# A change to a kernel

A Trainium2 kernel in Tile. Each change is traced through the code before it is run; then its result is given, and at the end why.

## The inputs

From the reference program:

~~~python
D_MODEL = 1024
BATCH = 1
SEQ = 1024
DEPTH = 2
CONV_WIDTH = D_MODEL // 2
CONV_KSIZE = 31
RWKV_WIDTH = D_MODEL // 2
RWKV_HEAD = 64
RWKV_HEADS = RWKV_WIDTH // RWKV_HEAD
W_LORA = 64
A_LORA = 32
RWKV_IN = 3 * RWKV_WIDTH + 2 * (W_LORA + A_LORA)
EVEN_COLS = 3 * CONV_WIDTH + RWKV_IN + RWKV_WIDTH
GLA_HEADS = 4
GLA_DK = D_MODEL // 2
GLA_DV = D_MODEL
GLA_HK = GLA_DK // GLA_HEADS
GLA_HV = GLA_DV // GLA_HEADS
GLA_RANK = 16
GLA_TAU = 16.0
GLA_CHUNK = 64
ODD_COLS = 2 * GLA_DK + 2 * GLA_DV + 2 * GLA_RANK
DEEPNORM_ALPHA = (2 * DEPTH) ** 0.25
DEEPNORM_BETA = (8 * DEPTH) ** -0.25
LN_EPS = 1e-5
RWKV_GN_EPS = 64e-5
RMS_EPS = 1e-6
kernel_name = "hybrid_conv_rwkv7_gla_deepnorm_encoder"
_first_inputs = setup_inputs
_narrow_inputs = setup_inputs
~~~

The reference program's inputs, by name, type and shape:

~~~text
x: float32 [1, 1024, 1024]
l0_w_in: float32 [1024, 3776]
l0_conv_w: float32 [31, 512]
l0_conv_b: float32 [512]
l0_conv_ln_g: float32 [512]
l0_conv_ln_b: float32 [512]
l0_mu_shift: float32 [1728]
l0_w0: float32 [2, 512]
l0_w_up: float32 [2, 64, 512]
l0_a0: float32 [2, 512]
l0_a_up: float32 [2, 32, 512]
l0_k_k: float32 [512]
l0_k_a: float32 [512]
l0_r_k: float32 [8, 64]
l0_gn_g: float32 [512]
l0_gn_b: float32 [512]
l0_w_out: float32 [1024, 1024]
l0_ln_g: float32 [1024]
l0_ln_b: float32 [1024]
l1_w_in: float32 [1024, 3104]
l1_g_up: float32 [2, 16, 512]
l1_g_bias: float32 [2, 512]
l1_norm_g: float32 [1024]
l1_w_out: float32 [1024, 1024]
l1_ln_g: float32 [1024]
l1_ln_b: float32 [1024]
~~~

## The kernel

This version passes the check below. Parts that the changes do not touch are left out, as marked.

~~~python
import math
import numpy as np
import concourse.bass as bass
import concourse.tile as tile
from concourse import mybir
F32 = mybir.dt.float32
F32R = mybir.dt.float32r
U32 = mybir.dt.uint32
AF = mybir.ActivationFunctionType
ALU = mybir.AluOpType
PSUM = bass.MemoryType.PSUM
DRAM = bass.MemoryType.DRAM
P = 128
T = 1024
D = 1024
KT = D // P
CW = 512
NT = CW // P
KS = 31
HALO = KS // 2
ROWS = [slice(0, 64), slice(64, 128)]
LN_EPS = 1e-5
GN_EPS = 64e-5
RMS_EPS = 1e-6
ALPHA = 4.0 ** 0.25
CD = 0.5 * math.exp(-0.5)
L = 64
SLOTS = 7
SLOTS_X = 4
NCH = T // L
ZR = 96
V_MU = 0
V_MUL = 12
V_CB = 14
V_CG = 18
V_CLB = 22
V_KK = 26
V_KA = 30
V_RK = 34
V_GG = 38
V_GB = 42
V_NG = 46
V_CWT = 54
V_N = V_CWT + 4 * KS
C_ID = 0
C_MS = 128
C_IND = 256
C_SC = 384
C_KM = 896
C_YM = 960
C_N = 1088
D_SG = 0
D_ML = 512
D_MU = 640
D_N = 768
GH = 4
HV = 256
RANK = 16
R2 = 2 * RANK
GR = 3 * R2 + 2
def prog(tc, I, out, dbg=None):
    nc = tc.nc
    V, SP = nc.vector, nc.sync
    E = {"dbg": dbg}
    cp = tc.alloc_tile_pool(name="const", bufs=1, reuse_waits="tile")
    dp = tc.alloc_tile_pool(name="scratch", bufs=1, space=DRAM)
    cst = cp.tile([P, C_N], F32, name="cst")
    vec = cp.tile([P, V_N], F32, name="vec")
    eps = cp.tile([P, 4], F32, name="eps")
# ... lines 70 to 73 left out
    E["dts"] = cp.tile([P, 2, NT, NCH], F32, name="dts")
    E["ab"] = dp.tile([NCH, P, 2, NT, L, 2], F32, name="abd")
    E["kr"] = dp.tile([NCH, P, 2, NT, 2, L], F32, name="krd")
    E["vt"] = dp.tile([2, T, CW], F32, name="vtd")
    E["bv"] = dp.tile([P, NT, T], F32, name="bvd")
    E["ga"] = dp.tile([P, NT, T], F32, name="gad")
    E["gb"] = dp.tile([P, NT, T], F32, name="gbd")
    E["y"] = dp.tile([NCH, P, 2, NT, L], F32, name="yd")
    E["cv"] = dp.tile([P, NT, T], F32, name="cvd")
    E["xa"] = dp.tile([T, D], F32, name="xad")
    E["x1"] = dp.tile([T, D], F32, name="x1d")
    E["v1"] = dp.tile([P, KT, HV], F32, name="v1d")
    xp = tc.alloc_tile_pool(name="x", bufs=1, side="right", reuse_waits="tile")
    fp = tc.alloc_tile_pool(name="fps", bufs=2, space=PSUM, side="right", reuse_waits="tile")
    fp2 = tc.alloc_tile_pool(name="fps2", bufs=2, space=PSUM, side="right", reuse_waits="tile")
    cvp = tc.alloc_tile_pool(name="conv", bufs=1, side="right", reuse_waits="tile")
    gate = phase_a(tc, I, E, xp, [fp, fp2], cvp)
    if dbg is not None and "stopA" in dbg:
        for n in ("kr", "bk", "vt", "bv", "dts"):
            if n in dbg:
                SP.dma_start(dbg[n], E[n])
    delta = Delta(tc, E, I["zero"], fp)
    bz = tc.alloc_tile_pool(name="bz", bufs=2, reuse_waits="tile")
    delta.solve(bz, 0)
    gate(FIRST)
    pw = tc.alloc_tile_pool(name="m0a", bufs=1, reuse_waits="tile")
    half = lambda h: Out(tc, E, I["wo0"][:, 0:NT, h * 512:h * 512 + 512], pw, "owa", 2)
    first = half(0)
    conv_norm(tc, E, lambda n: cvp.tile([P, NT, 2 * P], F32, name="c", tag=("up", "cv")[n % 2]))
# ... lines 103 to 112 left out
    with tc.high_priority():
        for n in range(EAGER):
            conv.tile(0, n, nc.vector)
    rest = list(range(EAGER, 2 * KT))
    def fill(m):
        for n in rest[:m]:
            conv.tile(n // KT, n % KT)
        del rest[:m]
    def between(s):
        if s in INV:
            delta.invert(INV[s], bz)
        fill(PER[s] if s < len(PER) else 0)
# ... lines 125 to 141 left out
    cp.release()
def mm3(nc, ps, lhs, rhs, first, last):
    (lh, ll), (rh, rl) = lhs, rhs
    nc.tensor.matmul(ps, lhsT=lh, rhs=rh, start=first, stop=False)
    nc.tensor.matmul(ps, lhsT=lh, rhs=rl, start=False, stop=False)
    nc.tensor.matmul(ps, lhsT=ll, rhs=rh, start=False, stop=last)
HEADS = [(4 + t, t, 8 + t) for t in range(NT)]
CONV = [(12 + t, 16 + t) for t in range(NT)]
GATES = [(20 + j,) for j in range(2 * NT)]
EARLY = [CONV[0], HEADS[0], CONV[1], HEADS[1], CONV[2], HEADS[2], CONV[3], HEADS[3]]
LATE = GATES
FIRST = 3
EAGER = 4
JFP = 8
INV = {0: 2, 2: 3}
PER = (0,2,2,2,2,2,2,1)
SHARE = 704
def phase_a(tc, I, E, xp, pools, cvp):
    nc = tc.nc
    PE, V, A, G, SP = nc.tensor, nc.vector, nc.scalar, nc.gpsimd, nc.sync
    ST = nc.sync
    cst, vec, ident = E["cst"], E["vec"], E["ident"]
    xh = xp.tile([P, KT, T], F32R, name="xh")
    xl = xp.tile([P, KT, T], F32R, name="xl")
    def load_w(src, m):
        res = []
        s3 = src.rearrange("p (k m) -> p k m", m=m)
        for k in range(0, KT, 4):
            w = xp.tile([P, 4, P], F32, name="w", tag="w", bufs=2)
            wh = xp.tile([P, 4, P], F32R, name="wh", tag="wh", bufs=4)
            wl = xp.tile([P, 4, P], F32R, name="wl", tag="wl", bufs=4)
            SP.dma_start(w[:, :, :m], s3[:, k:k + 4])
            split(nc, wh[:, :, :m], wl[:, :, :m], w[:, :, :m], nc.gpsimd if k else nc.vector)
            res.append((wh, wl))
        return res, m
    todo = [(I["w0l"][d], ZR) for d in range(2)]
    for j in EARLY + LATE:
        todo += [(I["w0"][i], P) for i in j]
    ahead = []
    def fetch():
        if todo:
            ahead.append(load_w(*todo.pop(0)))
    def project():
        ws, m = ahead.pop(0)
        pools.append(pools.pop(0))
        res = [pools[0].tile([P, 512], F32, name="ps", tag="ps") for h in range(2)]
        for k4, (wh, wl) in enumerate(ws):
            for h in range(2):
                for k in range(4):
                    xx = [x_[:, 4 * k4 + k, hs[h]] for x_ in (xh, xl)]
                    mm3(nc, res[h][:m], (wh[:, k, :m], wl[:, k, :m]), xx, 4 * k4 + k == 0, 4 * k4 + k == KT - 1)
        fetch()
        return res
    hs = [slice(0, 512), slice(512, 1024)]
    def conv(t):
        pss = project()
        up = cvp.tile([P, T + 2 * HALO], F32, name="up", tag="up")
        V.memset(up[:, 0:HALO], 0.0)
        V.memset(up[:, HALO + T:], 0.0)
        for h in range(2):
            A.activation(up[:, HALO + h * 512:HALO + h * 512 + 512], pss[h], AF.Tanh, scale=0.5)
        pss = project()
        for h in range(2):
            u = up[:, HALO + h * 512:HALO + h * 512 + 512]
            V.scalar_tensor_tensor(u, u, 1.0, pss[h], ALU.add, ALU.mult)
        return t, up
    def taps(t, up):
        w = lambda i: vec[:, V_CWT + t * KS + i:V_CWT + t * KS + i + 1]
        cv = cvp.tile([P, T], F32, name="cv", tag="cv")
        V.tensor_scalar(cv, up[:, 0:T], w(0), vec[:, V_CB + t:V_CB + t + 1], ALU.mult, ALU.add)
        for i in range(1, KS):
            V.scalar_tensor_tensor(cv, up[:, i:i + T], w(i), cv, ALU.mult, ALU.add)
        ST.dma_start(E["cv"][:, t], cv)
    with (
        tc.tile_pool(name="a1", bufs=1, reuse_waits="tile") as p1,
        tc.tile_pool(name="a2", bufs=2, reuse_waits="tile") as p2,
        tc.tile_pool(name="atr", bufs=4, space=PSUM, reuse_waits="tile") as pt,
    ):
        fetch()
        for k in range(KT):
            xs = p1.tile([P, T], F32, name="xs", tag=("zk", "zr", "zv", "kk")[k % 4], bufs=2)
# ... lines 223 to 229 left out
        uwh = p1.tile([P, 2, CW], F32R, name="uwh")
        uwl = p1.tile([P, CW], F32R, name="uwl")
        uah = p1.tile([P, CW], F32R, name="uah")
        ual = p1.tile([P, CW], F32R, name="ual")
        us = p1.tile([P, 2, CW], F32, name="us", tag="zk", bufs=2)
# ... lines 235 to 238 left out
        us = p1.tile([P, CW], F32, name="us", tag="zr", bufs=2)
        SP.dma_start(us, I["aup"])
        split(nc, uah, ual, us)
        omu = p1.tile([P, 14], F32, name="omu")
        hmu = p1.tile([P, 14], F32, name="hmu")
        ka2 = p1.tile([P, 4], F32, name="ka2")
        oka2 = p1.tile([P, 4], F32, name="oka2")
        rk2 = p1.tile([P, NT], F32, name="rk2")
        one = p1.tile([P, P], F32R, name="one")
# ... lines 248 to 252 left out
        wa = p1.tile([P, 2, 2, NT], F32, name="wa")
# ... lines 254 to 257 left out
        def by_head(src, name):
            hi = p2.tile([P, 512], F32R, name="hh", tag="ta")
            lo = p2.tile([P, 512], F32R, name="hl", tag="b")
            split(nc, hi, lo, src, G)
            ps = pt.tile([P, 512], F32, name=name, tag="pt")
            PE.matmul(ps, lhsT=one, rhs=hi, start=True, stop=False)
            PE.matmul(ps, lhsT=one, rhs=lo, start=False, stop=True)
            return ps
        def shifted(pss, m, col, dst):
            z = p2.tile([P, T + 2], F32, name="z", tag="z")
            V.memset(z[:m, 0:1], 0.0)
            V.memset(z[:m, T + 1:T + 2], 0.0)
            for h in range(2):
                A.copy(z[:m, 1 + h * 512:513 + h * 512], pss[h][:m])
            A.activation(dst, z[:m, 1:T + 1], AF.Copy, scale=omu[:m, col:col + 1])
            sm = p2.tile([P, T], F32, name="sm", tag="sm", bufs=1)
            G.tensor_tensor(sm[:m], z[:m, 0:T], z[:m, 2:T + 2], ALU.add)
            V.scalar_tensor_tensor(dst, sm[:m], hmu[:m, col:col + 1], dst, ALU.mult, ALU.add)
        low = [p1.tile([P, T], F32R, name=f"low{d}") for d in range(2)]
        loa = p1.tile([P, T], F32R, name="loa")
        for d in range(2):
            pss = project()
            lo = p2.tile([ZR, T], F32, name="lo", tag="kms", bufs=2)
            shifted(pss, ZR, V_MUL + d, lo)
            A.activation(lo[0:64], lo[0:64], AF.Tanh)
            hi = low[d][0:64] if d == 0 else p2.tile([64, T], F32R, name="hi", tag="sm", bufs=1)
# ... lines 284 to 287 left out
            ah = p2.tile([ZR, T], F32R, name="ah", tag="kms", bufs=2)
# ... lines 289 to 291 left out
        def heads(t):
            zs = []
            for j, nm in ((4, "k"), (0, "r"), (8, "v")):
                pss = project()
                z = p1.tile([P, T], F32, name="z" + nm, tag="z" + nm, bufs=2)
                shifted(pss, P, V_MU + j + t, z)
                zs.append(z)
                if nm == "k":
                    kk = p1.tile([P, T], F32, name="kk", tag="kk", bufs=2)
# ... lines 301 to 307 left out
                if nm == "v":
                    zr = p2.tile([P, T], F32, name="zr", tag="kms", bufs=2)
                    G.tensor_copy(zr, z[:, ::-1])
                    for d, zd in enumerate((z, zr)):
                        dst = E["vt"][d].rearrange("(n p) (e q c) -> p n e q c", p=P, e=2, c=64)
                        for h in range(2):
                            ps = pt.tile([P, 4, P], F32, name="pvt", tag="pt")
                            for n in range(4):
                                PE.transpose(ps[:, n, :], zd[:, (4 * h + n) * P:(4 * h + n + 1) * P], ident)
                            vt = p2.tile([P, 4, 2, 64], F32, name="vt", tag="vt")
# ... lines 318 to 321 left out
            kms = p2.tile([P, T], F32, name="kms", tag="kms", bufs=2)
            c3 = lambda ap: ap.rearrange("p (n i) -> p n i", i=L)
            for d in range(2):
                rev = (lambda ap: ap) if d == 0 else (lambda ap: ap[:, ::-1])
                for h in range(2):
                    tk = hs[h] if d == 0 else hs[1 - h]
                    nn = slice(8 * h, 8 * h + 8)
                    b = p2.tile([P, 512], F32, name="b", tag="b")
                    ta = p2.tile([P, 512], F32, name="ta", tag="ta")
# ... lines 331 to 335 left out
                    ):
                        ps = pt.tile([P, 512], F32, name="plo", tag="pt")
# ... lines 338 to 342 left out
                    e = p2.tile([P, 8, L + 1], F32, name="e", tag="e")
# ... lines 344 to 347 left out
                    km = p2.tile([P, 512], F32, name="km", tag="km") if d else kms[:, tk]
                    A.activation(km, ta, AF.Identity, scale=ka2[:, t:t + 1], bias=oka2[:, t:t + 1])
                    G.tensor_tensor(km, km, rev(k[:, tk]), ALU.mult)
                    ab = p2.tile([P, 8, L, 2], F32, name="ab", tag="ab", bufs=1)
                    kr = p2.tile([P, 8, 2, L], F32, name="kr", tag="kr", bufs=1)
# ... lines 353 to 362 left out
        def bonus(t, kms, r, v):
            G.tensor_tensor(kms, kms, r, ALU.mult)
            A.activation(kms, kms, AF.Copy, scale=rk2[:, t:t + 1])
            for h in range(2):
                ps = by_head(kms[:, hs[h]], "pbo")
                V.tensor_tensor(v[:, hs[h]], v[:, hs[h]], ps, ALU.mult)
            A.activation(v, v, AF.Identity, bias=vec[:, V_GB + t:V_GB + t + 1])
            ST.dma_start(E["bv"][:, t], v)
        def gate(j):
            dst = E["gb" if j >= NT else "ga"]
            pss = project()
            for h in range(2):
                g = cvp.tile([P, 512], F32, name="g", tag="g", bufs=2)
                A.activation(g, pss[h], AF.Silu if j >= NT else AF.Copy)
                ST.dma_start(dst[:, j % NT, hs[h]], g)
# ... lines 378 to 392 left out
class Delta:
    def __init__(self, tc, E, zero, fp):
        self.tc, self.E, self.zero, self.fp = tc, E, zero, fp
        pool = lambda **kw: tc.alloc_tile_pool(reuse_waits="tile", **kw)
        self.pi = pool(name="bi", bufs=1)
        self.pm = pool(name="bmm", bufs=2, space=PSUM)
        self.pools = [self.pm]
        self.batch, self.halves, self.spv, self.my = [], {}, {}, {}
    def close(self):
        for p in self.pools[::-1]:
            p.release()
    def solve(self, bz, b, now=True):
        self.batch.append(self.pi.tile([P, 4, 2, NT, L], F32, name=f"xa{b}"))
        for s in range(4 * b, 4 * b + 4):
            self.system(s, bz)
        if now:
            self.invert(b, bz)
    def system(self, s, bz):
        nc, E = self.tc.nc, self.E
        ab = bz.tile([P, 2, NT, L, 2], F32, name="ab1", tag="ab1", bufs=3)
        nc.sync.dma_start(ab, E["ab"][s])
        strict = E["cst"][:, C_MS:C_MS + 64].unsqueeze(1).broadcast_to([P, 2 * NT, L])
        ps = self.pm.tile([P, 2 * NT, L], F32, name="psa", tag="mm")
        for d in range(2):
            for t in range(NT):
                for e, rw in enumerate(ROWS):
                    nc.tensor.matmul(ps[ROWS[1 - e], d * NT + t], lhsT=ab[rw, d, t, :, 0], rhs=ab[rw, d, t, :, 1], start=True, stop=True)
        nc.vector.tensor_tensor(self.batch[s // 4][:, s % 4].rearrange("p d t i -> p (d t) i"), ps, strict, ALU.mult)
    def invert(self, bi, bz):
        nc = self.tc.nc
        V = nc.vector
        eng = nc.gpsimd if bi % 2 else V
        xa = self.batch[bi]
        z = bz.tile([P, 32, 32], F32, name="zi", tag="zi")
        xn = bz.tile([P, 32, 32], F32, name="xn", tag="xn")
# ... lines 428 to 433 left out
        for j in range(1, 31):
            tmp = bz.tile([P, 31 - j, j], F32, name="tmp", tag=f"tmp{bi % 2}")
# ... lines 436 to 445 left out
    def join(self, s):
        nc, pm = self.tc.nc, self.pm
        PE, A = nc.tensor, nc.scalar
        U = 2 * NT
# ... lines 450 to 452 left out
        ps = pool.tile([P, 2, U, 32], F32, name="pj", tag=tag)
# ... lines 454 to 464 left out
    def load(self, s):
        nc, E = self.tc.nc, self.E
        SP = nc.sync
        ab, kr, ls, rs = self.stacks[s % 2]
        f = lambda ap: ap.rearrange("p d t i -> p (d t) i")
        for e, rw in enumerate(ROWS):
            SP.dma_start(ab[rw, :, :, P - P * e:2 * P - P * e].rearrange("p d t c -> p (d t) c"),
                         E["ab"][s, rw].rearrange("p d t i w -> p (d t) (i w)"))
        for w in range(2):
            SP.dma_start(f(kr[:, :, :, 2 * w]), f(E["kr"][s, :, :, :, w]))
        copy = nc.scalar.copy if s < 2 else nc.gpsimd.tensor_copy
        for e, rw in enumerate(ROWS):
            copy(f(ls[rw, :, :, e, 64 - 64 * e:128 - 64 * e]), f(kr[rw, :, :, 0]))
            copy(f(rs[rw, :, :, e, 64:]), f(kr[rw, :, :, 2]))
    def operands(self, s):
        nc, E, pm = self.tc.nc, self.E, self.pm
        PE, V, A = nc.tensor, nc.vector, nc.scalar
# ... lines 482 to 484 left out
        kc = self.p2.tile([P, 2, NT, P], F32, name="kc", tag="kc", bufs=1)
        my = self.p2.tile([P, 2, NT, 2, P], F32, name="my", tag="my")
        self.my[s] = my
        causal = lambda r: cst[r, C_MS + 64:C_MS + 128].unsqueeze(1).broadcast_to([64, NT, 64])
        for d in range(2):
            ps = pm.tile([P, NT, P], F32, name="psb", tag="mm")
# ... lines 491 to 496 left out
            ps = pm.tile([P, NT, P], F32, name="psk", tag="mm")
# ... lines 498 to 501 left out
        for d in range(2):
            ps = pm.tile([P, NT, P], F32, name="psg", tag="mm")
# ... lines 504 to 511 left out
        for d in range(2):
            for h in range(2):
                ts = slice(2 * h, 2 * h + 2)
                ps = self.py.tile([P, 2, 2, P], F32, name="psm", tag="my")
# ... lines 516 to 522 left out
    def values(self, s):
        sp = self.p2.tile([P, 2, NT, 2, L], F32, name="spv", tag="spv")
        src = self.E["vt"].rearrange("d n (e t c) -> d n e t c", e=2, c=L)
        for d in range(2):
            for e in range(2):
                self.tc.nc.sync.dma_start(sp[ROWS[1 - e], d, :, e, :], src[d, s * L:s * L + L, e])
        self.spv[s] = sp
    def chain(self, s):
        nc = self.tc.nc
        PE, V, A = nc.tensor, nc.vector, nc.scalar
        my, spv = self.my.pop(s), self.spv.pop(s)
        heads = [(t, e) for t in range(NT) for e in range(2)]
        if s + 1 < NCH:
            for d in range(2):
                pf = self.pf.tile([P, NT, L], F32, name="pf", tag="pf")
# ... lines 538 to 542 left out
        yst = self.p2.tile([P, 2, NT, L], F32, name="yst", tag="yst", bufs=1)
        py = self.pf.tile([P, 2, NT, L], F32, name="py", tag="py", bufs=1)
# ... lines 545 to 551 left out
    def run(self, between):
        tc, V, A = self.tc, self.tc.nc.vector, self.tc.nc.scalar
        self.p2 = tc.alloc_tile_pool(name="b2", bufs=2, reuse_waits="tile", side="right")
        self.py = tc.alloc_tile_pool(name="bpy", bufs=2, space=PSUM, reuse_waits="tile")
        self.pf = tc.alloc_tile_pool(name="bpf", bufs=1, space=PSUM, reuse_waits="tile")
# ... lines 557 to 560 left out
        for i in range(2):
            ls = self.p2.tile([P, 2, NT, 2, P], F32, name=f"ls{i}", bufs=1)
            rs = self.p2.tile([P, 2, NT, 2, P], F32, name=f"rs{i}", bufs=1)
            ab = self.p2.tile([P, 2, NT, 2 * P], F32, name=f"ab{i}", bufs=1)
            kr = self.p2.tile([P, 2, NT, 3, L], F32, name=f"kr{i}", bufs=1)
# ... lines 566 to 592 left out
LNEXP = "natural_log_exp_and_others"
def rsqrt(nc, y, v, eps, pool):
    V, A = nc.vector, nc.scalar
    n = y.shape[-1]
    ve = pool.tile([P, n], F32, name="nve", tag="nve")
    t = pool.tile([P, n], F32, name="nt", tag="nt")
    V.tensor_scalar(ve, v, eps, None, ALU.add)
    A.activation(y, ve, AF.Ln)
    A.activation(y, y, AF.Exp, scale=-0.5)
    V.tensor_tensor(t, y, y, ALU.mult)
    V.scalar_tensor_tensor(t, t, -0.5, ve, ALU.mult, ALU.mult)
    V.scalar_tensor_tensor(y, t, 1.5, y, ALU.add, ALU.mult)
def conv_norm(tc, E, tile_c):
    nc = tc.nc
    PE, V, A, G, SP = nc.tensor, nc.vector, nc.scalar, nc.gpsimd, nc.sync
    vec, ident = E["vec"], E["ident"]
    fl = lambda ap: ap.rearrange("p t i -> p (t i)")
    with tc.tile_pool(name="cn", bufs=2, reuse_waits="tile") as pk, tc.tile_pool(name="cnp", bufs=2, space=PSUM, reuse_waits="tile") as pp:
        mv = pk.tile([P, KT, 2], F32, name="mv", bufs=1)
        rs = pk.tile([P, KT, 2], F32, name="rs", bufs=1)
        ct = pk.tile([P, KT, NT, P], F32, name="ct", bufs=1)
        for n in range(KT):
# ... lines 615 to 617 left out
            ps = pp.tile([P, NT, P], F32, name="pct", tag="ps")
# ... lines 619 to 621 left out
            st = pk.tile([P, 6], F32, name="st", tag="st")
# ... lines 623 to 628 left out
        for n in range(KT):
            tk = slice(n * P, n * P + P)
            ga = pk.tile([P, NT, P], F32, name="ga", tag="ga")
# ... lines 632 to 634 left out
            ps = pp.tile([P, NT, P], F32, name="pcb", tag="ps")
# ... lines 636 to 644 left out
            SP.dma_start(E["ga"][:, :, tk], c[:, :, half])
def split(nc, hi, lo, src, eng=None):
    nc.scalar.copy(hi, src)
    (eng or nc.vector).tensor_tensor(lo, src, hi.bitcast(F32), ALU.subtract)
class Out:
    def __init__(self, tc, E, w, pw, tag, stages=2, room=None):
        nc = tc.nc
        _, self.n, self.cols = w.shape
        self.tc, self.E = tc, E
        hs = [slice(h, h + 512) for h in range(0, self.cols, 512)]
        wh = pw.tile([P, self.n, self.cols], F32R, name=tag + "h", tag=tag + "h")
        wl = pw.tile([P, self.n - (room is not None), self.cols], F32R, name=tag + "l", tag=tag + "l")
        self.w = [[(wh[:, k, h], wl[:, k, h]) for h in hs] for k in range(self.n - (room is not None))]
        if room:
            self.w.append([(wh[:, self.n - 1, h], room.tile([P, 512], F32R, name="lor1")) for h in hs])
        for k in range(self.n):
            for i, h in enumerate(hs):
                ws = room.tile([P, 512], F32, name="gup") if room else pw.tile([P, 512], F32, name="ws", tag=tag + "s", bufs=stages)
                nc.sync.dma_start(ws, w[:, k, h])
                split(nc, *self.w[k][i], ws)
    def norm(self, rows, pw):
        self.lnr = pw.tile([P, 2, D], F32, name="lnr", bufs=1)
        self.tc.nc.sync.dma_start(self.lnr, rows.unsqueeze(0).broadcast_to([P, 2, D]))
    def add(self, lh, ll, resid, alpha, pk, pp, tag):
        nc = self.tc.nc
        x = pk.tile([P, self.cols], F32, name="xr", tag="xr", bufs=3)
        nc.sync.dma_start(x, resid)
        for h in range(0, self.cols, 512):
            hs = slice(h, h + 512)
            ps = pp.tile([P, 512], F32, name="po", tag=tag)
            for k in range(self.n):
                mm3(nc, ps, (lh(k), ll(k)), self.w[k][h // 512], k == 0, k == self.n - 1)
            nc.vector.scalar_tensor_tensor(x[:, hs], x[:, hs], alpha, ps, ALU.mult, ALU.add)
        return x
    def layernorm(self, x, pk, share=0):
        nc, E = self.tc.nc, self.E
        V, A, G = nc.vector, nc.scalar, nc.gpsimd
        st = pk.tile([P, 2, 6], F32, name="ost", tag="ost")
        mv = pk.tile([P, 4], F32, name="omv", tag="omv")
# ... lines 684 to 696 left out
class ConvHalf:
    def __init__(self, tc, I, E, fp, half, first):
        self.tc, self.I, self.E, self.fp, self.half, self.proj = tc, I, E, fp, half, [first]
        self.pk = tc.alloc_tile_pool(name="m0b", bufs=2, reuse_waits="tile")
    def tile(self, h, n, eng=None):
        nc, E, pk = self.tc.nc, self.E, self.pk
        if len(self.proj) == h:
            self.proj.append(self.half(h))
        tk, hs = slice(n * P, n * P + P), slice(h * 512, h * 512 + 512)
        c = pk.tile([P, NT, P], F32, name="ya", tag="c")
        nc.sync.dma_start(c, E["ga"][:, :, tk])
        lh = pk.tile([P, NT, P], F32R, name="lh", tag="lh")
        ll = pk.tile([P, NT, P], F32R, name="ll", tag="ll")
        split(nc, lh, ll, c, eng or nc.gpsimd)
        x = self.proj[h].add(lambda k: lh[:, k], lambda k: ll[:, k], self.I["x"][tk, hs], ALPHA, pk, self.fp, "ps")
        nc.sync.dma_start(E["xa"][tk, hs], x)
def mix0(tc, I, E, fp, delta):
    nc = tc.nc
    PE, V, A, G, SP = nc.tensor, nc.vector, nc.scalar, nc.gpsimd, nc.sync
# ... lines 716 to 718 left out
    wbp = tc.alloc_tile_pool(name="m0w", bufs=1, reuse_waits="tile")
    proj = Out(tc, E, I["wo0"][:, NT:], wbp, "owb", 2)
    def block(i, stage):
        res = [delta.pi.tile([P, KT, HV], F32R, name=f"blk{i}{j}", tag=f"xa{2 * i + j}") for j in range(2)]
        for k in range(0, KT, 2):
            w = stage()
            load = SP.dma_start(w, I["w1"][i].rearrange("p (k m) -> p k m", m=HV)[:, k:k + 2])
            if i:
                tc.keep_in_program_order(load)
            split(nc, res[0][:, k:k + 2], res[1][:, k:k + 2], w)
        return res
    vh, vl = block(0, lambda: wbp.tile([P, 2, HV], F32, name="ws", tag="owbs", bufs=2))
    pk = tc.alloc_tile_pool(name="m0c", bufs=2, reuse_waits="tile")
    cen = pk.tile([P, P], F32R, name="cen", bufs=1)
    V.scalar_tensor_tensor(cen, ind, -1.0 / 64, ident, ALU.mult, ALU.add)
    one = pk.tile([P, P], F32R, name="one", bufs=1)
    V.tensor_copy(one, ind)
    delta.close()
    x1p = tc.alloc_tile_pool(name="x1", bufs=1, side="right", reuse_waits="tile")
    x1 = [x1p.tile([P, KT, T], F32R, name=f"x1{i}") for i in "hl"]
    pp = tc.alloc_tile_pool(name="m0t", bufs=6, space=PSUM, reuse_waits="tile")
    tc.keep_in_program_order(A.preload_act_table_set(LNEXP))
    def load(n):
        tk = slice(n * P, n * P + P)
        y = pk.tile([P, NT, P], F32, name="yf", tag="yf", bufs=3)
        yb = pk.tile([P, NT, P], F32, name="yb", tag="yb")
        gb = pk.tile([P, NT, P], F32, name="gb", tag="gb")
        bv = pk.tile([P, NT, P], F32, name="bv", tag="bv")
        for c in range(2):
            cs = slice(c * L, c * L + L)
            SP.dma_start(y[:, :, cs], E["y"][2 * n + c, :, 0])
            SP.dma_start(yb[:, :, cs], E["y"][NCH - 2 - 2 * n + c, :, 1])
        SP.dma_start(gb, E["gb"][:, :, tk])
        SP.dma_start(bv, E["bv"][:, :, tk])
        return y, yb, gb, bv
    def by_head(m, src, name):
        hi, lo = (wbp.tile([P, NT * P], F32R, name=nm, tag="owbs", bufs=2) for nm in ("hi", "lo"))
        split(nc, hi, lo, src)
        ps = fp.tile([P, 512], F32, name=name, tag="ps")
        PE.matmul(ps, lhsT=m, rhs=hi, start=True, stop=False)
        PE.matmul(ps, lhsT=m, rhs=lo, start=False, stop=True)
        return ps
    def rwkv(y, yb, gb, bv):
        lh = pk.tile([P, NT, P], F32R, name="lh", tag="lh", bufs=3)
        ll = pk.tile([P, NT, P], F32R, name="ll", tag="ll", bufs=3)
# ... lines 764 to 768 left out
        A.activation(fl(yb), pv, AF.Ln, scale=1.0 / 64, bias=E["eps_gn"])
        A.activation(yb, yb, AF.Exp, scale=-0.5)
# ... lines 771 to 776 left out
    def turn(n, x):
        tk = slice(n * P, n * P + P)
        for h in range(2):
            pt = pp.tile([P, NT, P], F32, name="px", tag="ps")
            for k in range(NT):
                PE.transpose(pt[:, k], x[:, (4 * h + k) * P:(4 * h + k + 1) * P], ident)
            split(nc, x1[0][:, 4 * h:4 * h + 4, tk], x1[1][:, 4 * h:4 * h + 4, tk], pt)
    lp = tc.alloc_tile_pool(name="l1c", bufs=2, reuse_waits="tile", side="right")
    gup = [lp.tile([GR, CW], F32R, name="gup") for d in range(2)]
    lor = [lp.tile([GR, 512], F32R, name="lor1") for h in range(2)]
    wv = tc.alloc_tile_pool(name="m0v", bufs=2, reuse_waits="tile", side="right")
    wr2 = wv.tile([P, KT, 2 * R2], F32R, name="wr2", bufs=1)
    def weights():
        wr = wv.tile([P, KT, R2], F32, name="wr", tag="w1")
        tc.keep_in_program_order(SP.dma_start(wr, I["w1l"].rearrange("p (k m) -> p k m", m=R2)))
        A.copy(wr2[:, :, 0:R2], wr)
        V.tensor_tensor(wr2[:, :, R2:], wr, wr2[:, :, 0:R2].bitcast(F32), ALU.subtract)
        for d in range(2):
            gs = wv.tile([GR, CW], F32, name="gs", tag="w1")
            SP.dma_start(gs, I["gup"][:, d])
            A.copy(gup[d], gs)
            V.tensor_tensor(gup[d][2 * R2:GR - 1], gs[2 * R2:GR - 1], gup[d][2 * R2:GR - 1].bitcast(F32), ALU.subtract)
            V.memset(lor[d][3 * R2:].bitcast(F32), 1.0)
    def low(n0, n1):
        tk = slice(n0 * P, n1 * P)
        m = tk.stop - tk.start
        ps = pp.tile([P, 512], F32, name="psl", tag="ps")
# ... lines 804 to 809 left out
        t = wv.tile([R2, 512], F32, name="lt", tag="w1")
# ... lines 811 to 819 left out
    def values(n):
        tk = slice(n * P, n * P + P)
        ps = pp.tile([P, HV], F32, name="psv", tag="ps")
        for k in range(KT):
            mm3(nc, ps, (x1[0][:, k, tk], x1[1][:, k, tk]), (vh[:, k], vl[:, k]), k == 0, k == KT - 1)
        v = wv.tile([P, HV], F32, name="v", tag="v")
        A.copy(v, ps)
        SP.dma_start(E["v1"][:, n], v)
    proj.norm(I["ln0"], wv)
    order = [3, 4, 2, 5, 1, 6, 0, 7]
    loaded = [load(n) for n in order[:2]]
    ahead = []
    def step(i):
        if i < KT:
            ahead.append(rwkv(*loaded.pop(0)))
        if i + 2 < KT:
            loaded.append(load(order[i + 2]))
# ... lines 837 to 839 left out
    for i, n in enumerate(order):
# ... lines 841 to 848 left out
        if i == 2:
            kq = block(1, lambda: wv.tile([P, 2, HV], F32, name="w1", tag="w1"))
# ... lines 851 to 867 left out
def layer1(tc, I, E, x1, x1p, start, out):
    nc = tc.nc
    PE, V, A, G, SP = nc.tensor, nc.vector, nc.scalar, nc.gpsimd, nc.sync
    vec, ident = E["vec"], E["ident"]
    x1h, x1l = x1
    hs = [slice(0, 512), slice(512, 1024)]
    lp, gup, lor, kq, first = start
    wp = tc.alloc_tile_pool(name="g1w", bufs=2, side="right", reuse_waits="tile")
    pp = tc.alloc_tile_pool(name="g1p", bufs=3, space=PSUM, reuse_waits="tile")
    o = None
    todo = [(I["w1"][i], HV) for i in range(2, 3 * GH)]
    ahead = [kq]
    def fetch():
        if not todo:
            return
        src, m = todo.pop(0)
        wh = wp.tile([P, KT, HV], F32R, name="w1h", tag="w1h")
        wl = wp.tile([P, KT, HV], F32R, name="w1l", tag="w1l")
        for k in range(0, KT, 2):
            w = wp.tile([P, 2, HV], F32, name="w1", tag="w1")
            SP.dma_start(w, src.rearrange("p (k m) -> p k m", m=m)[:, k:k + 2])
            split(nc, wh[:, k:k + 2], wl[:, k:k + 2], w)
        ahead.append((wh, wl))
    def project(w, j):
        wh, wl = w
        js = slice(j * P, j * P + P)
        for h in range(2):
            ps = pp.tile([P, 512], F32, name="ps1", tag="ps1")
            for k in range(KT):
                mm3(nc, ps, (wh[:, k, js], wl[:, k, js]), (x1h[:, k, hs[h]], x1l[:, k, hs[h]]), k == 0, k == KT - 1)
            yield h, ps
    pz = tc.alloc_tile_pool(name="g1z", bufs=1, space=PSUM, reuse_waits="tile")
    def gates(t):
        w = ahead.pop(0)
        for j in range(2):
            for h, ps in project(w, j):
                g = wp.tile([P, NT, P], F32, name="g1", tag="w1")
                A.activation(g.rearrange("p n i -> p (n i)"), ps, AF.Silu)
                pt = pz.tile([P, NT, P], F32, name="pot", tag="z")
                ob = o[:, t, 4 * h:4 * h + 4, j * P:j * P + P]
                for n in range(NT):
                    PE.transpose(pt[:, n], ob[:, n], ident)
                V.scalar_tensor_tensor(ob, pt, vec[:, V_NG + 2 * t + j:V_NG + 2 * t + j + 1], g, ALU.mult, ALU.mult)
        fetch()
    with (
        tc.tile_pool(name="g1b", bufs=2, side="right", reuse_waits="tile") as pb,
        tc.tile_pool(name="g1q", bufs=4, space=PSUM, reuse_waits="tile") as pq,
    ):
# ... lines 916 to 922 left out
        def decays(t):
            res = []
            for d in range(2):
                b = pb.tile([P, T], F32, name="b1", tag="b1", bufs=4)
                rev = (lambda ap: ap) if d == 0 else (lambda ap: ap[:, ::-1])
                for h in range(2):
                    ps = pz.tile([P, 512], F32, name="pz", tag="z")
                    PE.matmul(ps, lhsT=gup[d][:, t * P:t * P + P], rhs=lor[h], start=True, stop=True)
                    bh = b[:, hs[h]]
                    A.activation(bh, ps, AF.Abs)
                    A.activation(bh, bh, AF.Exp, scale=-1.0)
                    A.activation(bh, bh, AF.Ln, bias=1.0)
                    V.scalar_tensor_tensor(bh, ps, 0.0, bh, ALU.min, ALU.subtract)
                    V.tensor_tensor_scan(rev(bh), sg, rev(bh), 0.0, ALU.mult, ALU.add)
                mid, end = (63, 127) if d == 0 else (64, 0)
                bm = pb.tile([P, 2, KT], F32, name="bm", tag="bm", bufs=4)
                V.tensor_copy(bm[:, 0], n3(b)[:, :, mid])
                V.tensor_tensor(n3(b), n3(b), bm[:, 0].unsqueeze(2).broadcast_to([P, KT, P]), ALU.subtract)
                nxt = slice(1, KT) if d == 0 else slice(0, KT - 1)
                cur = slice(0, KT - 1) if d == 0 else slice(1, KT)
                V.tensor_tensor(bm[:, 1, cur], n3(b)[:, cur, end], bm[:, 0, nxt], ALU.add)
                A.activation(bm[:, 1, cur], bm[:, 1, cur], AF.Exp, scale=1.0 / 16)
                res.append((b, bm[:, 1]))
            return res
        def inputs(t):
            vt = pb.tile([P, KT, HV], F32, name="vt1", tag="vt1")
            if t == 0:
                SP.dma_start(vt, E["v1"])
            else:
                wh, wl = ahead.pop(0)
            for m in range(NT if t else 0):
                ps = pp.tile([P, 2, HV], F32, name="psv", tag="ps1")
                for i in range(2):
                    tk = slice((2 * m + i) * P, (2 * m + i + 1) * P)
                    for k in range(KT):
                        mm3(nc, ps[:, i], (x1h[:, k, tk], x1l[:, k, tk]), (wh[:, k], wl[:, k]), k == 0, k == KT - 1)
                A.copy(vt[:, 2 * m:2 * m + 2], ps)
            if t:
                fetch()
            w = ahead.pop(0)
            zk = pb.tile([P, T], F32, name="zk1", tag="zk1", bufs=1)
            zq = pb.tile([P, T], F32, name="zq1", tag="zq1", bufs=1)
            for h, ps in project(w, 0):
                A.copy(zk[:, hs[h]], ps)
            for h, ps in project(w, 1):
                A.activation(zq[:, hs[h]], ps, AF.Copy, scale=float(P) ** -0.5)
            if t:
                fetch()
            return vt, zk, zq
        def attend(t, dec, vt, zk, zq):
            qs, ks, Ss = [], [], []
            for d in range(2):
                b, _ = dec[d]
                eng = G if d else V
                e = pb.tile([P, T], F32, name="e1", tag="e1")
# ... lines 978 to 980 left out
                eng.tensor_tensor(e, zq, e, ALU.mult)
                qs.append(e)
                ks.append(b)
            for d in range(2):
                decay = dec[d][1]
                if d == 0:
                    S = o[:, t]
                elif t < GH - 1:
                    S = o[:, GH - 1]
                else:
                    S = pb.tile([P, KT, HV], F32, name="S1", tag="vt1")
                prev = None
                for h in (range(2) if d == 0 else range(1, -1, -1)):
                    pt = pq.tile([P, 4, P], F32, name="pkt", tag="q")
                    for n in range(4):
                        PE.transpose(pt[:, n], ks[d][:, (4 * h + n) * P:(4 * h + n + 1) * P], ident)
                    kt = pb.tile([P, 4, P], F32, name="kt1", tag="kt1", bufs=3)
                    A.copy(kt, pt)
                    for n in (range(4 * h, 4 * h + 4) if d == 0 else range(4 * h + 3, 4 * h - 1, -1)):
                        n1 = n + 1 if d == 0 else n - 1
                        if not 0 <= n1 < KT:
                            continue
                        pu = pq.tile([P, HV], F32, name="pu", tag="q")
                        PE.matmul(pu, lhsT=kt[:, n % 4], rhs=vt[:, n], start=True, stop=True)
                        if prev is None:
                            V.tensor_scalar(S[:, n1], pu, decay[:, n:n + 1], None, ALU.mult)
                        else:
                            V.tensor_tensor(S[:, n1], S[:, n], pu, ALU.add)
                            V.tensor_scalar(S[:, n1], S[:, n1], decay[:, n:n + 1], None, ALU.mult)
                        prev = n1
                Ss.append(S)
            ss = pb.tile([P, KT], F32, name="ss", tag="ss")
            for m in range(NT):
                psc = pq.tile([P, 2, 2, P], F32, name="psc1", tag="q")
                po = pq.tile([P, 2, HV], F32, name="po1", tag="q")
                for i in range(2):
                    tk = slice((2 * m + i) * P, (2 * m + i + 1) * P)
                    for d in range(2):
                        PE.matmul(psc[:, d, i], lhsT=ks[d][:, tk], rhs=qs[d][:, tk], start=True, stop=True)
                pr = pb.tile([P, 2, P], F32, name="pr", tag="pr")
                V.tensor_tensor(pr, psc[:, 0], two(ml), ALU.mult)
                V.copy_predicated(pr, two(mu), psc[:, 1])
                for i in range(2):
                    n = 2 * m + i
                    tk = slice(n * P, n * P + P)
                    terms = []
                    if n > 0:
                        terms.append((qs[0][:, tk], Ss[0][:, n]))
                    if n < KT - 1:
                        terms.append((qs[1][:, tk], Ss[1][:, n]))
                    terms.append((pr[:, i], vt[:, n]))
                    for j, (l_, r_) in enumerate(terms):
                        PE.matmul(po[:, i], lhsT=l_, rhs=r_, start=j == 0, stop=j == len(terms) - 1)
                for i in range(2):
                    n = 2 * m + i
                    A.activation(o[:, t, n], po[:, i], AF.Square, accum_out=ss[:, n:n + 1])
                V.tensor_copy(o[:, t, 2 * m:2 * m + 2], po)
            V.tensor_scalar(ss, ss, 1.0 / HV, None, ALU.mult)
            rsqrt(nc, ss, ss, RMS_EPS, pb)
            G.tensor_tensor(o[:, t], o[:, t], ss.unsqueeze(2).broadcast_to([P, KT, HV]), ALU.mult)
        dec = decays(0)
        args = inputs(0)
        first.release()
        op = tc.alloc_tile_pool(name="g1o", bufs=1, reuse_waits="tile")
        o = op.tile([P, GH, KT, HV], F32, name="o")
        for t in range(GH):
            nxt = decays(t + 1) if t + 1 < GH else None
            attend(t, dec, *args)
            if nxt:
                dec, args = nxt, inputs(t + 1)
    gates(0)
    gates(1)
    with tc.tile_pool(name="h1w", bufs=1, reuse_waits="tile") as pw:
        proj = Out(tc, E, I["wo1"], pw, "owc", room=lp)
        gates(2)
        gates(3)
# ... lines 1057 to 1061 left out
        with (
            tc.tile_pool(name="h1", bufs=1, side="right", reuse_waits="tile") as p1,
            tc.tile_pool(name="h2", bufs=2, side="right", reuse_waits="tile") as pk,
            tc.tile_pool(name="h1p", bufs=4, space=PSUM, reuse_waits="tile") as pp,
        ):
            tc.keep_in_program_order(A.preload_act_table_set(LNEXP))
            proj.norm(I["ln1"], p1)
            def parts(n):
                lh = pk.tile([P, GH, 2, P], F32R, name="lh1", tag="lh1")
                ll = pk.tile([P, GH, 2, P], F32R, name="ll1", tag="ll1")
                split(nc, lh, ll, o[:, :, n].rearrange("p t (j i) -> p t j i", j=2))
                return lh, ll
# ... lines 1074 to 1087 left out
    def tiles(w):
        n = w.shape[1] // P
        return c(w.reshape(KT, P, n, P).transpose(2, 1, 0, 3).reshape(n, P, KT * P))
    def cols(v):
        return v.reshape(-1, P).T
# ... lines 1093 to 1151 left out
def kernel(**inputs):
    import concourse.bacc as bacc
    from concourse.bass_utils import run_bass_kernel_spmd
    nc = bacc.Bacc("TRN2", target_bir_lowering=False, num_devices=1)
    arrays = layout(inputs)
    I = {k: nc.dram_tensor(k, v.shape, F32, kind="ExternalInput").ap() for k, v in arrays.items()}
    out = nc.dram_tensor("out", (T, D), F32, kind="ExternalOutput").ap()
    with tile.TileContext(nc, schedule_with_timeline_sim=True) as tc:
        prog(tc, I, out)
    r = run_bass_kernel_spmd(nc, [arrays], core_ids=[0])
    return r.results[0]["out"].reshape(1, T, D)
~~~

## The check

Each version is built for the chip and then run in the instruction-level simulator with its race detector on. The run must end, and the outputs must be finite and agree with the reference within bounds. A version can fail by a data race, a semaphore race, a deadlock, NaN or inf, wrong values, a read of memory that it has not written, or a refusal by the build. The simulator fills memory that was never written with NaN and refuses most reads of bytes that still belong to an earlier tile. Tile gives a tile its slot at its first write; tiles of one tag take their slots in the order in which the code first writes them, while other ready work may be reordered; a deadlock over slots is found when the kernel is built. The race detector takes semaphore waits and drains, with what follows from them, as order. Queue order serves between TensorE's matmuls and transposes, except in the row-tile case below; on another engine it does not order a compute instruction's write after an earlier compute instruction's read, whatever the distance. It also counts as data races, when nothing orders them, two engines on one PSUM bank and 32-partition quadrant, reads included; two matmuls from different row tiles of one tiling mode into one bank and quadrant; and two Pool instructions in which different Q7 cores both read or both write the same 16 partitions, the cores being counted from each operand's start partition. A wait on an engine's compute instruction covers its earlier compute instructions. Most reads of SBUF or PSUM bytes last written under another tensor's name are refused, padding included.

## Change 1, to the kernel above

~~~diff
--- before.py
+++ after.py
@@ -82,7 +82,7 @@
     E["cv"] = dp.tile([P, NT, T], F32, name="cvd")
     E["xa"] = dp.tile([T, D], F32, name="xad")
     E["x1"] = dp.tile([T, D], F32, name="x1d")
-    E["v1"] = dp.tile([P, KT, HV], F32, name="v1d")
+    E["v1"] = [dp.tile([P, KT, HV], F32R, name=f"v1d{i}") for i in "hl"]
     xp = tc.alloc_tile_pool(name="x", bufs=1, side="right", reuse_waits="tile")
     fp = tc.alloc_tile_pool(name="fps", bufs=2, space=PSUM, side="right", reuse_waits="tile")
     fp2 = tc.alloc_tile_pool(name="fps2", bufs=2, space=PSUM, side="right", reuse_waits="tile")
@@ -822,9 +822,10 @@
         ps = pp.tile([P, HV], F32, name="psv", tag="ps")
         for k in range(KT):
             mm3(nc, ps, (x1[0][:, k, tk], x1[1][:, k, tk]), (vh[:, k], vl[:, k]), k == 0, k == KT - 1)
-        v = wv.tile([P, HV], F32, name="v", tag="v")
-        A.copy(v, ps)
-        SP.dma_start(E["v1"][:, n], v)
+        v = [wv.tile([P, HV], F32R, name=f"v{i}", tag=f"v{i}") for i in "hl"]
+        split(nc, *v, ps)
+        for i in range(2):
+            SP.dma_start(E["v1"][i][:, n], v[i])
     proj.norm(I["ln0"], wv)
     order = [3, 4, 2, 5, 1, 6, 0, 7]
     loaded = [load(n) for n in order[:2]]
@@ -875,7 +876,7 @@
     wp = tc.alloc_tile_pool(name="g1w", bufs=2, side="right", reuse_waits="tile")
     pp = tc.alloc_tile_pool(name="g1p", bufs=3, space=PSUM, reuse_waits="tile")
     o = None
-    todo = [(I["w1"][i], HV) for i in range(2, 3 * GH)]
+    todo = [(I["w1"][i], HV) for i in (3, 2, 5, 4, 7, 6, *range(2 * GH, 3 * GH))]
     ahead = [kq]
     def fetch():
         if not todo:
@@ -945,20 +946,6 @@
                 res.append((b, bm[:, 1]))
             return res
         def inputs(t):
-            vt = pb.tile([P, KT, HV], F32, name="vt1", tag="vt1")
-            if t == 0:
-                SP.dma_start(vt, E["v1"])
-            else:
-                wh, wl = ahead.pop(0)
-            for m in range(NT if t else 0):
-                ps = pp.tile([P, 2, HV], F32, name="psv", tag="ps1")
-                for i in range(2):
-                    tk = slice((2 * m + i) * P, (2 * m + i + 1) * P)
-                    for k in range(KT):
-                        mm3(nc, ps[:, i], (x1h[:, k, tk], x1l[:, k, tk]), (wh[:, k], wl[:, k]), k == 0, k == KT - 1)
-                A.copy(vt[:, 2 * m:2 * m + 2], ps)
-            if t:
-                fetch()
             w = ahead.pop(0)
             zk = pb.tile([P, T], F32, name="zk1", tag="zk1", bufs=1)
             zq = pb.tile([P, T], F32, name="zq1", tag="zq1", bufs=1)
@@ -968,8 +955,25 @@
                 A.activation(zq[:, hs[h]], ps, AF.Copy, scale=float(P) ** -0.5)
             if t:
                 fetch()
-            return vt, zk, zq
+            return zk, zq
+        def values(t):
+            v = [pb.tile([P, KT, HV], F32R, name=f"v1{i}", tag=f"v1{i}", bufs=1) for i in "hl"]
+            if t == 0:
+                for i in range(2):
+                    SP.dma_start(v[i], E["v1"][i])
+                return v
+            wh, wl = ahead.pop(0)
+            for m in range(NT):
+                ps = pp.tile([P, 2, HV], F32, name="psv", tag="ps1")
+                for i in range(2):
+                    tk = slice((2 * m + i) * P, (2 * m + i + 1) * P)
+                    for k in range(KT):
+                        mm3(nc, ps[:, i], (x1h[:, k, tk], x1l[:, k, tk]), (wh[:, k], wl[:, k]), k == 0, k == KT - 1)
+                split(nc, v[0][:, 2 * m:2 * m + 2], v[1][:, 2 * m:2 * m + 2], ps)
+            fetch()
+            return v
         def attend(t, dec, vt, zk, zq):
+            vh, vl = vt
             qs, ks, Ss = [], [], []
             for d in range(2):
                 b, _ = dec[d]
@@ -983,30 +987,32 @@
                 ks.append(b)
             for d in range(2):
                 decay = dec[d][1]
-                if d == 0:
-                    S = o[:, t]
-                elif t < GH - 1:
-                    S = o[:, GH - 1]
+                if d == 0 or t < GH - 1:
+                    S = [o[:, GH - 1 if d else t, n] for n in range(KT)]
                 else:
-                    S = pb.tile([P, KT, HV], F32, name="S1", tag="vt1")
+                    S = []
+                    for z in ("zk1", "zq1"):
+                        room = pb.tile([P, 4, HV], F32, name="S1", tag=z, bufs=1)
+                        S += [room[:, n] for n in range(4)]
                 prev = None
                 for h in (range(2) if d == 0 else range(1, -1, -1)):
                     pt = pq.tile([P, 4, P], F32, name="pkt", tag="q")
                     for n in range(4):
                         PE.transpose(pt[:, n], ks[d][:, (4 * h + n) * P:(4 * h + n + 1) * P], ident)
-                    kt = pb.tile([P, 4, P], F32, name="kt1", tag="kt1", bufs=3)
-                    A.copy(kt, pt)
+                    kh = pb.tile([P, 4, P], F32R, name="kh1", tag="kh1")
+                    kl = pb.tile([P, 4, P], F32R, name="kl1", tag="kl1")
+                    split(nc, kh, kl, pt)
                     for n in (range(4 * h, 4 * h + 4) if d == 0 else range(4 * h + 3, 4 * h - 1, -1)):
                         n1 = n + 1 if d == 0 else n - 1
                         if not 0 <= n1 < KT:
                             continue
                         pu = pq.tile([P, HV], F32, name="pu", tag="q")
-                        PE.matmul(pu, lhsT=kt[:, n % 4], rhs=vt[:, n], start=True, stop=True)
+                        mm3(nc, pu, (kh[:, n % 4], kl[:, n % 4]), (vh[:, n], vl[:, n]), True, True)
                         if prev is None:
-                            V.tensor_scalar(S[:, n1], pu, decay[:, n:n + 1], None, ALU.mult)
+                            V.tensor_scalar(S[n1], pu, decay[:, n:n + 1], None, ALU.mult)
                         else:
-                            V.tensor_tensor(S[:, n1], S[:, n], pu, ALU.add)
-                            V.tensor_scalar(S[:, n1], S[:, n1], decay[:, n:n + 1], None, ALU.mult)
+                            V.tensor_tensor(S[n1], S[n], pu, ALU.add)
+                            V.tensor_scalar(S[n1], S[n1], decay[:, n:n + 1], None, ALU.mult)
                         prev = n1
                 Ss.append(S)
             ss = pb.tile([P, KT], F32, name="ss", tag="ss")
@@ -1017,20 +1023,19 @@
                     tk = slice((2 * m + i) * P, (2 * m + i + 1) * P)
                     for d in range(2):
                         PE.matmul(psc[:, d, i], lhsT=ks[d][:, tk], rhs=qs[d][:, tk], start=True, stop=True)
-                pr = pb.tile([P, 2, P], F32, name="pr", tag="pr")
+                pr = pb.tile([P, 2, P], F32, name="pr", tag="pr", bufs=1)
                 V.tensor_tensor(pr, psc[:, 0], two(ml), ALU.mult)
                 V.copy_predicated(pr, two(mu), psc[:, 1])
+                ph = pb.tile([P, 2, P], F32R, name="ph", tag="ph")
+                pl = pb.tile([P, 2, P], F32R, name="pl", tag="pl")
+                split(nc, ph, pl, pr)
                 for i in range(2):
                     n = 2 * m + i
                     tk = slice(n * P, n * P + P)
-                    terms = []
-                    if n > 0:
-                        terms.append((qs[0][:, tk], Ss[0][:, n]))
-                    if n < KT - 1:
-                        terms.append((qs[1][:, tk], Ss[1][:, n]))
-                    terms.append((pr[:, i], vt[:, n]))
-                    for j, (l_, r_) in enumerate(terms):
-                        PE.matmul(po[:, i], lhsT=l_, rhs=r_, start=j == 0, stop=j == len(terms) - 1)
+                    terms = [(d, n) for d in range(2) if 0 <= n + 2 * d - 1 < KT]
+                    for j, (d, n) in enumerate(terms):
+                        PE.matmul(po[:, i], lhsT=qs[d][:, tk], rhs=Ss[d][n], start=j == 0, stop=False)
+                    mm3(nc, po[:, i], (ph[:, i], pl[:, i]), (vh[:, n], vl[:, n]), not terms, True)
                 for i in range(2):
                     n = 2 * m + i
                     A.activation(o[:, t, n], po[:, i], AF.Square, accum_out=ss[:, n:n + 1])
@@ -1039,7 +1044,7 @@
             rsqrt(nc, ss, ss, RMS_EPS, pb)
             G.tensor_tensor(o[:, t], o[:, t], ss.unsqueeze(2).broadcast_to([P, KT, HV]), ALU.mult)
         dec = decays(0)
-        args = inputs(0)
+        args = values(0), *inputs(0)
         first.release()
         op = tc.alloc_tile_pool(name="g1o", bufs=1, reuse_waits="tile")
         o = op.tile([P, GH, KT, HV], F32, name="o")
@@ -1047,7 +1052,8 @@
             nxt = decays(t + 1) if t + 1 < GH else None
             attend(t, dec, *args)
             if nxt:
-                dec, args = nxt, inputs(t + 1)
+                zs = inputs(t + 1)
+                dec, args = nxt, (values(t + 1), *zs)
     gates(0)
     gates(1)
     with tc.tile_pool(name="h1w", bufs=1, reuse_waits="tile") as pw:
~~~

### Trace

1. The diff in order.
 - `E["v1"]` becomes two DRAM tiles of dtype F32R, `v1dh` and `v1dl`.
 - `values(n)` in mix0 makes two F32R SBUF tiles (tags `vh`, `vl`), fills them by `split`, and stores each with `SP.dma_start`.
 - `todo` in layer1 is reordered to 3, 2, 5, 4, 7, 6, 8..11.
 - `inputs(t)` loses its value part. A new `values(t)` makes F32R tiles `v1h`/`v1l`, bufs=1, loaded by `SP.dma_start` at t=0 and by projection plus `split` otherwise.
 - In `attend`, `S` becomes a list, with tags `zk1`/`zq1` reused at t=3. `kt1` becomes `kh1`/`kl1`, `pr` drops to one slot, `ph`/`pl` are added, and three matmuls become mm3.
 - The call order of inputs and values changes.

2. Weight order. Does each consumer get the block it expects? Before, `inputs(1)` popped block 2 for values and then block 3 for k and q. Now `zs = inputs(t + 1)` comes first and pops 3, then `values(t + 1)` pops 2. For t=2 they pop 5 and 4; for t=3, 7 and 6. The gates then pop 8..11. `inputs(0)` pops `kq`, block 1, as before. Each t≥1 still makes two pops and two fetches, so `w1h`/`w1l` with two slots see the same cadence. The initial fetches lie in lines 916 to 922, left out, and the diff does not touch them.

3. `split(nc, *v, ps)` in mix0. ACT writes `v[0]` from PSUM. VectorE then subtracts with one PSUM input (`ps`) and one SBUF input (`hi.bitcast(F32)`), which is inside the limit of one PSUM tensor input. ACT and VectorE both read one bank, and VectorE also needs ACT's result `hi`, so the data dependency orders the two reads. Shapes are [128,256] throughout.

4. `SP.dma_start(E["v1"][i][:, n], v[i])`. Is this transfer legal on the SP queue? The source is an F32R SBUF tile and the destination an F32R DRAM tile. By name the dtypes match. The Trainium skill's DMA page (DMA: Bandwidth & Descriptors) says that a cast during DMA is available only from the GpSimd queue, that this is enforced when the kernel is built, and that a float32r source is read as float32, so that a float32r destination always counts as a cast. Here the source is therefore F32 and the destination F32R: a cast, issued from SP, a hardware-descriptor queue. Nothing here uses `.bitcast(F32)` on the destination. Nothing later in the diff changes the queue.

5. Do the printed loads of the passing code write F32R by DMA? `load_w` loads `w` as F32 and then splits. `Out` loads `ws` as F32. `block` loads `w` as F32. `weights` loads `wr` and `gs` as F32 and makes `gup[d]` with `A.copy`. Every printed DMA lands in F32, and F32R tiles are made by engine writes. The left-out lines might hold another case; they are not guessed at. Step 4 stands.

6. `SP.dma_start(v[i], E["v1"][i])` at t=0 is the same case: destination F32R `v1h`/`v1l`, source F32R DRAM, queue SP. A second refusal of the same kind would follow.

7. `values(t)` for t≥1. Each `ps` is [128,2,256] F32, one 2 KiB bank. The group i=0 is finished before i=1 starts, so clearing bits in the bank loses no partial sum. `split` writes [128,2,256] into each half. The tags have bufs=1, so `values(1)` waits for the last reads of `attend(0)`, which were issued earlier. No instruction of `attend(0)` needs `values(1)`, hence no cycle.

8. `S` at t=3, d=1. Two rooms of [128,4,256] F32 are 4096 bytes, equal to `zk1`/`zq1` at 1024×4. The old tenants are written by `inputs(3)` and their reads sit at the top of `attend(3)`: `eng.tensor_tensor(e, zq, e, ALU.mult)` is printed, while the read of `zk` lies in 978 to 980. All precede the new writes in code order. The trips run n=7 to n1=6 (second room, first write), then n=6 to 5, and at the end n=1 to 0; n=0 gives n1=-1 and is skipped. S[7] of this direction is neither written nor read: in the output loop d=1 needs n+1<8. No unwritten read.

9. For t<3, d=1 uses `o[:, GH - 1, n]`, the same bytes as before; for d=0, `o[:, t, n]`. Slices are [128,256], matching `pu`.

10. Output terms. `0 <= n + 2 * d - 1 < KT`: n=0 gives only d=1, n=4 gives both, n=7 gives only d=0. The loop rebinds `n` to its own value. `start=j == 0` opens the group, and `mm3(..., not terms, True)` gets first=False and closes it. Mixed F32 and F32R matmuls add into fp32 PSUM, each having operands of one kind. Group i=1 opens after i=0 has closed in the bank. `pu` uses first=True, last=True: a full group by itself.

11. `pr` with one slot: `split(nc, ph, pl, pr)` reads it, and the next m waits for those reads, which are already issued. `kh1`/`kl1` with two slots are both written by `split` before use. These close.

12. Space in pool g1b: `vt1` 16 KiB, `kt1` 6 KiB and `pr` 2 KiB give way to 16 KiB (`v1h`, `v1l`), 8 KiB (`kh1`, `kl1`), 4 KiB (`ph`, `pl`) and 1 KiB. That is 24 against 29 KiB, a growth of 5 KiB; wv grows by 2 KiB. The total is not formed here, so this stays a lesser risk of refusal, of the same letter.

13. Weighing. The arithmetic, ordering and slots of the rewrite hold up in the printed lines. The one fault that does not depend on a schedule is the F32R destination on SP in steps 4 and 6, met as soon as `values(n)` in mix0 is traced. The forecast is that the build refuses the kernel at that DMA as a casting DMA off the GpSimd queue. The remaining doubt is whether the builder treats equal F32R names as no cast.

Verdict before the run: the build refuses it (chance of passing: 14 in 100).

### Result

The version was refused by the build.

~~~text
ValueError: only gpsimd can initiate dmas that cast (dtypes that differ, or float32r to float32r), but attempted to cast in_=AP(tensor=Tile(name='vh_7973', shape=VecI64([128, 256]), dtype=dt.float32r, base_partition=0, manual_sbuf_range=None, manual_base_name=None, donated_from=None), offset=0, ap=[[256, 128], [1, 256]], const_val=None, runtime_checks=(), dep_tracking_offset=None) to out=AP(tensor=Tile(name='v1dh_78', shape=VecI64([128, 8, 256]), dtype=dt.float32r, base_partition=0, manual_sbuf_range=None, manual_base_name=None, donated_from=None), offset=768, ap=[[2048, 128], [1, 256]], const_val=None, runtime_checks=(), dep_tracking_offset=None)
  line 1166, in kernel: prog(tc, I, out)
  line 130, in prog: x1, x1p, start = mix0(tc, I, E, fp, delta)
  line 855, in mix0: values(n)
  line 828, in values: SP.dma_start(E["v1"][i][:, n], v[i])
~~~

## Trying a fix

Steps 4 and 6 found it: `vh_7973` to `v1dh_78`, float32r to float32r, leaves from SP. The spill can move as F32 without a cast; the reload into `v1h`/`v1l` must produce F32R, so its cast belongs on GpSimd.

~~~diff
--- before.py
+++ after.py
@@ -83,5 +83,5 @@
     E["xa"] = dp.tile([T, D], F32, name="xad")
     E["x1"] = dp.tile([T, D], F32, name="x1d")
-    E["v1"] = [dp.tile([P, KT, HV], F32R, name=f"v1d{i}") for i in "hl"]
+    E["v1"] = [dp.tile([P, KT, HV], F32, name=f"v1d{i}") for i in "hl"]
     xp = tc.alloc_tile_pool(name="x", bufs=1, side="right", reuse_waits="tile")
     fp = tc.alloc_tile_pool(name="fps", bufs=2, space=PSUM, side="right", reuse_waits="tile")
@@ -826,5 +826,5 @@
         split(nc, *v, ps)
         for i in range(2):
-            SP.dma_start(E["v1"][i][:, n], v[i])
+            SP.dma_start(E["v1"][i][:, n], v[i].bitcast(F32))
     proj.norm(I["ln0"], wv)
     order = [3, 4, 2, 5, 1, 6, 0, 7]
@@ -961,5 +961,5 @@
             if t == 0:
                 for i in range(2):
-                    SP.dma_start(v[i], E["v1"][i])
+                    G.dma_start(v[i], E["v1"][i])
                 return v
             wh, wl = ahead.pop(0)
~~~

The store now has F32 on both sides, and the only casting DMAs, the two reloads at t=0, are issued by the engine that the message allows. Their values are already rounded, so the cast should leave them unchanged. The refusal hid the later build: pool g1b grows by 5 KiB and wv by 2 KiB per partition, against totals that rest on left-out lines. That space, and the two DMAs new to the Pool queue, are the main risks. Chance of passing: 70 in 100.

The patched version passed the check.

The pass confirms F32 stores from SP and casting reloads from GpSimd; the patched version was not run on a chip. The patch cures the fault and keeps the split spill, giving up the F32R DRAM dtype and SP for the reload. No hunk was tested alone. That the reload "must produce F32R" was not shown: `V.memset(lor[d][3 * R2:].bitcast(F32), 1.0)` writes an F32R tile as F32. A bitcast reload was not tried.

## Why change 1 failed

The rule is in the message and on the Trainium skill's DMA page: a float32r source is read as float32, so a float32r destination counts as a cast, and a casting DMA may be issued only from GpSimd. Before the change these lines were protected because `v`, `E["v1"]` and `vt` were all F32, so both the store and the load from SP kept one dtype, with no float32r at either end.

On a chip. The build refuses this version, so no program exists and nothing reaches a chip.

The trace in hindsight. The forecast of a refusal was right. Step 4 decided it, and step 6 named the same fault in the load at t = 0. Step 1 miscounts: two matmul calls of `attend` become mm3, the one into `pu` and the `pr` term into `po`, not three; nothing rests on it. The result settles the doubt at the end of step 13: equal F32R names still count as a cast. Step 8 leaned on left-out lines for the read of `zk`, and steps 2, 5 and 12 left initial fetches, other DMAs and the space total open. The refusal came before layer1 and settled none of them. The patched version keeps the tiles, the weight order and the slots of the change, and its pass bears out that the 29 KiB added in g1b against 24 KiB removed, and the 2 KiB growth in wv, fit.

To carry over. When a change turns a buffer that a DMA writes into float32r, check the issuing queue: a float32r destination counts as a cast even from a float32r source, and only gpsimd may issue it.
